# A change to a kernel

A Trainium2 kernel in Tile. Each change is traced through the code before it is run; then its result is given, and at the end why.

## The inputs

From the reference program:

~~~python
D_MODEL = 1024
BATCH = 1
SEQ = 1024
DEPTH = 1
N_MIXERS = 4
HEAD_DIM = 64
N_Q_HEADS = D_MODEL // HEAD_DIM
N_KV_HEADS = 4
GQA_GROUP = N_Q_HEADS // N_KV_HEADS
ATTN_Q_DIM = N_Q_HEADS * HEAD_DIM
ATTN_KV_DIM = N_KV_HEADS * HEAD_DIM
ATTN_IN_DIM = ATTN_Q_DIM + 2 * ATTN_KV_DIM
SWA_WINDOW = 128
SWA_BLOCK = 128
MOBA_BLOCK = 256
MOBA_TOP_K = 3
MOBA_Q_CHUNK = 64
GLA_HEADS = 4
GLA_KEY_DIM = D_MODEL // (2 * GLA_HEADS)
GLA_VAL_DIM = D_MODEL // GLA_HEADS
GLA_GATE_RANK = 16
GLA_GATE_TEMP = 16.0
GLA_IN_DIM = 2 * GLA_HEADS * GLA_KEY_DIM + 2 * GLA_HEADS * GLA_VAL_DIM + GLA_GATE_RANK
HGRN_EXPAND = 128
HGRN_HEADS = D_MODEL // HGRN_EXPAND
HGRN_KEY_DIM = HGRN_EXPAND
HGRN_VAL_DIM = D_MODEL // HGRN_HEADS
HGRN_IN_DIM = 4 * D_MODEL
LIN_CHUNK = 64
D_FF = ((8 * D_MODEL + 3 * 256 - 1) // (3 * 256)) * 256
RMS_EPS = 1e-6
kernel_name = 'hybrid_swa_moba_gla_hgrn2_trunk'
_drawn_inputs = setup_inputs
def setup_inputs(seed: int = 0) -> dict:
    key = jax.random.key(seed)
    ks = jax.random.split(key, 20)
    n_a, n_b, n_c, n_d = [(DEPTH - kind + N_MIXERS - 1) // N_MIXERS for kind in range(N_MIXERS)]
    def normal(k, shape):
        return jax.random.normal(k, shape, jnp.float32)
    def dense(k, shape, fan_in):
        return normal(k, shape) * (fan_in ** -0.5)
    def gain(k, shape):
        return 1.0 + 0.02 * normal(k, shape)
    return {
        'x': normal(ks[0], (BATCH, SEQ, D_MODEL)),
        'norm_mix': gain(ks[1], (DEPTH, D_MODEL)),
        'norm_ffn': gain(ks[2], (DEPTH, D_MODEL)),
        'swa_w_in': dense(ks[3], (n_a, D_MODEL, ATTN_IN_DIM), D_MODEL),
        'swa_sinks': 0.5 * normal(ks[4], (n_a, N_Q_HEADS)),
        'swa_w_out': dense(ks[5], (n_a, ATTN_Q_DIM, D_MODEL), ATTN_Q_DIM),
        'moba_w_in': dense(ks[6], (n_b, D_MODEL, ATTN_IN_DIM), D_MODEL),
        'moba_w_out': dense(ks[7], (n_b, ATTN_Q_DIM, D_MODEL), ATTN_Q_DIM),
        'gla_w_in': dense(ks[8], (n_c, D_MODEL, GLA_IN_DIM), D_MODEL),
        'gla_w_decay_up': dense(ks[9], (n_c, GLA_GATE_RANK, GLA_HEADS * GLA_KEY_DIM), GLA_GATE_RANK),
        'gla_b_decay': 0.1 * normal(ks[10], (n_c, GLA_HEADS * GLA_KEY_DIM)),
        'gla_out_norm': gain(ks[11], (n_c, GLA_VAL_DIM)),
        'gla_w_out': dense(ks[12], (n_c, GLA_HEADS * GLA_VAL_DIM, D_MODEL), GLA_HEADS * GLA_VAL_DIM),
        'hgrn_w_in': dense(ks[13], (n_d, D_MODEL, HGRN_IN_DIM), D_MODEL),
        'hgrn_lb_logits': 0.5 * normal(ks[14], (DEPTH, HGRN_HEADS * HGRN_KEY_DIM)),
        'hgrn_out_norm': gain(ks[15], (n_d, HGRN_VAL_DIM)),
        'hgrn_w_out': dense(ks[16], (n_d, HGRN_HEADS * HGRN_VAL_DIM, D_MODEL), HGRN_HEADS * HGRN_VAL_DIM),
        'ffn_w_gate_up': dense(ks[17], (DEPTH, D_MODEL, 2 * D_FF), D_MODEL),
        'ffn_w_down': dense(ks[18], (DEPTH, D_FF, D_MODEL), D_FF),
        'final_norm': gain(ks[19], (D_MODEL,)),
    }
def setup_inputs(seed=0):
    import zlib
    import numpy as np
    out = dict(_drawn_inputs(seed))
    spreads = {}
    factors = {'norm_mix': 5.393, 'norm_ffn': 3.905, 'final_norm': 22.731, 'swa_sinks': 33.859}
    for name, (base, spread) in spreads.items():
        noise = np.random.default_rng([zlib.crc32(name.encode()), seed]).standard_normal(out[name].shape)
        drawn = base * np.exp(spread * noise) if base else spread * noise
        out[name] = __import__('jax').numpy.asarray(drawn.astype(out[name].dtype))
    for name, factor in factors.items():
        out[name] = (out[name] * factor).astype(out[name].dtype)
    return out
~~~

## The kernel

This version passes the check below.

~~~python
from contextlib import ExitStack
import numpy as np
import concourse.bass as bass
import concourse.tile as tile
from concourse import mybir
from concourse._compat import with_exitstack
from concourse.masks import make_identity
F32 = mybir.dt.float32
F32R = mybir.dt.float32r
AF = mybir.ActivationFunctionType
ALU = mybir.AluOpType
PSUM = bass.MemoryType.PSUM
DRAM = bass.MemoryType.DRAM
P = 128
T = 1024
D = 1024
NT = T // P
NK = D // P
HD = 64
NH = 16
NKV = 4
G = NH // NKV
FF = 2816
NF = FF // P
EPS = 1e-6
NEG = -3.0e38
@with_exitstack
def trunk_kernel(
    ctx: ExitStack,
    tc: tile.TileContext,
    x: bass.AP,
    norm_mix: bass.AP,
    norm_ffn: bass.AP,
    w_in: bass.AP,
    sinks: bass.AP,
    w_out: bass.AP,
    w_gu: bass.AP,
    w_dn: bass.AP,
    norm_fin: bass.AP,
    out: bass.AP,
):
    nc = tc.nc
    x = x[0]
    w_in = w_in[0]
    w_out = w_out[0]
    w_gu = w_gu[0]
    w_dn = w_dn[0]
    out = out[0]
    def f(ap):
        return ap.bitcast(F32)
    def split(hi, lo, src, hi_eng, lo_eng):
        if hi_eng is nc.scalar:
            nc.scalar.activation(hi, src, AF.Copy)
        else:
            hi_eng.tensor_copy(hi, src)
        lo_eng.tensor_tensor(lo, src, f(hi), ALU.subtract)
    const = ctx.enter_context(tc.tile_pool(name="const", bufs=1))
    hpool = ctx.enter_context(tc.tile_pool(name="hpool", bufs=1))
    rows = ctx.enter_context(tc.tile_pool(name="rows", bufs=1, side="right", reuse_waits="tile"))
    wp = ctx.enter_context(tc.tile_pool(name="wp", bufs=3, side="right"))
    dram = ctx.enter_context(tc.tile_pool(name="scratch", bufs=1, space=DRAM))
    psg = ctx.enter_context(tc.tile_pool(name="psum_g", bufs=4, space=PSUM))
    psa = ctx.enter_context(tc.tile_pool(name="psum_a", bufs=4, space=PSUM))
    ident = const.tile([P, P], F32, name="ident")
    small = const.tile([P, 2 + 3 * NH + 8], F32, name="small")
    sink_bc, sink_sc, nslope = (small[:, 2 + i * NH : 2 + (i + 1) * NH] for i in range(3))
    qscale = small[:, 2 + 3 * NH :]
    HH = hpool.tile([P, 4, 2, NK, 2 * P], F32R, name="HH")
    q_dram = [[dram.tile([P, 4, G, P], F32, name=f"qs_{i}_{kv}") for kv in range(NKV)] for i in range(2)]
    x2_dram = [dram.tile([P, D], F32, name=f"x2s_{t}") for t in range(NT)]
    act_dram = [dram.tile([P, T], F32, name=f"act_{c}") for c in range(NF)]
    def hslot(t):
        return HH[:, t // 2], (t % 2) * P
    def o_slot(n, p):
        off = (n % 2) * P
        return HH[:, n // 2, :, p * G : (p + 1) * G, off : off + P]
    def row(name, tag):
        return rows.tile([P, D], F32, tag=tag, name=name, bufs={"xa": 4, "xb": 2, "wbc": 1}[tag])
    def stats(name):
        return rows.tile([P, 4], F32, tag="ssq", name=name, bufs=4)
    class Norm:
        def __init__(self, t, xt, w_row, key):
            self.t, self.xt, self.w_row, self.key = t, xt, w_row, key
        def scale(self, halves=False):
            key = f"{self.key}_{self.t}"
            self.xn = row(f"xn_{key}", "xb")
            ssq = stats(f"ssq_{key}")
            if halves:
                h = D // 2
                nc.scalar.activation(self.xn[:, :h], self.xt[:, :h], AF.Square, accum_out=ssq[:, 0:1])
                nc.vector.scalar_tensor_tensor(
                    self.xn[:, h:], self.xt[:, h:], 1.0, self.xt[:, h:], ALU.mult, ALU.mult, accum_out=ssq[:, 3:4]
                )
                nc.gpsimd.tensor_tensor(ssq[:, 0:1], ssq[:, 0:1], ssq[:, 3:4], ALU.add)
            else:
                nc.scalar.activation(self.xn, self.xt, AF.Square, accum_out=ssq[:, 0:1])
            nc.gpsimd.tensor_scalar(ssq[:, 1:2], ssq[:, 0:1], 1.0 / D, EPS, ALU.mult, ALU.add)
            nc.gpsimd.tensor_tensor(ssq[:, 2:3], ssq[:, 1:2], small[:, 0:1], ALU.pow)
            self.r = ssq[:, 2:3]
        def apply(self, parts=1):
            w = D // parts
            for i in range(parts):
                s = slice(i * w, i * w + w)
                nc.vector.scalar_tensor_tensor(
                    self.xn[:, s], self.xt[:, s], self.r, self.w_row[:, s], ALU.mult, ALU.mult
                )
        def transpose(self):
            self.pts = []
            for b in range(2):
                pt = psa.tile([P, 4, P], F32, tag="a", name=f"pt_{self.key}_{self.t}_{b}")
                for i in range(4):
                    k = 4 * b + i
                    nc.tensor.transpose(pt[:, i, :], self.xn[:, k * P : (k + 1) * P], ident)
                self.pts.append(pt)
        def store(self):
            slot, off = hslot(self.t)
            for b in range(2):
                hi = slot[:, 0, 4 * b : 4 * b + 4, off : off + P]
                lo = slot[:, 1, 4 * b : 4 * b + 4, off : off + P]
                split(hi, lo, self.pts[b], nc.scalar, nc.vector)
    class Weights:
        def __init__(self):
            self.jobs, self.nl, self.ns, self.lo = [], 0, 0, {}
            self.target, self.held = 0, False
        def add(self, key, shape, loader, lo_eng, alloc=None):
            alloc = alloc or (lambda shape, name: wp.tile(shape, F32R, tag="wc", name=name, bufs=3))
            self.jobs.append((key, shape, loader, lo_eng, alloc))
        def load(self, upto):
            while self.nl < min(upto, len(self.jobs)):
                key, shape, loader, _, _ = self.jobs[self.nl]
                raw = wp.tile([P] + shape, F32, tag="raw", name=f"raw_{key}", bufs=3)
                loader(raw)
                self.lo[self.nl] = raw
                self.nl += 1
        def split(self, upto):
            while self.ns < min(upto, len(self.jobs)):
                self.load(self.ns + 1)
                key, shape, _, lo_eng, alloc = self.jobs[self.ns]
                w = alloc([P, 2] + shape, f"wc_{key}")
                split(w[:, 0], w[:, 1], self.lo[self.ns], nc.scalar, lo_eng)
                self.lo[self.ns] = w
                self.ns += 1
                self.load(self.ns + 3)
        def want(self, upto):
            self.target = max(self.target, upto)
            if not self.held:
                self.split(self.target)
        def get(self, i):
            self.split(i + 1)
            return self.lo[i]
    W = Weights()
    def cols(src, c0, cn=P):
        def go(raw):
            nc.sync.dma_start(raw, src[:, c0 : c0 + cn].rearrange("(k p) n -> p k n", p=P))
        return go
    def wo_rows(c, nh, raw):
        p, g = c // G, c % G
        for par in range(2):
            r0 = ((2 * p + par) * G + g) * HD
            nc.sync.dma_start(
                raw[par * HD : (par + 1) * HD],
                w_out[r0 : r0 + 2 * HD, nh * 512 : nh * 512 + 512].rearrange("(c d) n -> d c n", d=HD),
            )
    for half in range(2):
        for i in range(10):
            c0 = D + i * P if i < 2 else (i - 2) * P
            W.add(f"c{half}_{i}", [NK, P], cols(w_in, c0), nc.gpsimd)
    def add_wo(key, c, nh, eng, alloc=None):
        jobs[key, c // 2] = len(W.jobs)
        W.add(f"{key}_{nh}_{c}", [2, 512], lambda raw: wo_rows(c, nh, raw), eng, alloc)
    jobs = {}
    for nh in range(2):
        for c in range(0, 8, 2):
            add_wo(f"o0{nh}", c, nh, nc.gpsimd)
    for key, engs in (("oA", (nc.gpsimd, nc.gpsimd)), ("oB", (nc.vector, nc.gpsimd))):
        for c in range(0, 8, 2):
            for nh in range(2):
                add_wo(f"{key}{nh}", c, nh, engs[nh])
    class Stream:
        def __init__(self, gen):
            self.gen, self.late, self.done = gen, [], False
        def tick(self):
            ready = [e for e in self.late if e[0] <= 0]
            self.late = [[e[0] - 1, e[1]] for e in self.late if e[0] > 0]
            for e in ready:
                e[1]()
        def run(self, n):
            for _ in range(n):
                try:
                    delayed = next(self.gen)
                except StopIteration:
                    self.done = True
                    break
                if delayed:
                    self.late.append([6, delayed])
                self.tick()
        def finish(self):
            while not self.done:
                self.run(1)
            for e in self.late:
                e[1]()
            self.late = []
    def gemm_steps(ps, wc, half, ahead, delayed):
        hh = HH[:, 2 * half : 2 * half + 2]
        n = 0
        for k in range(NK):
            for wl, hl in ((0, 0), (0, 1), (1, 0)):
                nc.tensor.matmul(
                    ps, wc[:, wl, k], hh[:, :, hl, k, :], start=(n == 0), stop=(n == 3 * NK - 1)
                )
                n += 1
                if n == 8:
                    ahead()
                yield delayed if n == 3 * NK else None
    vpool_cm = tc.tile_pool(name="vpool", bufs=1)
    vpool = vpool_cm.__enter__()
    VV = vpool.tile([P, NT, 2, 4, HD], F32R, name="VV")
    kpool_cm = tc.tile_pool(name="kpool", bufs=1, side="right")
    kpool = kpool_cm.__enter__()
    KH = kpool.tile([P, NKV, T], F32R, name="KH")
    KL = kpool.tile([P, NKV, T], F32R, name="KL")
    early_cm = tc.tile_pool(name="early", bufs=1)
    early = early_cm.__enter__()
    new_qst = [lambda name: early.tile([P, 2, 4, P], F32R, tag="qst", name=name, bufs=2)]
    def slope(h):
        return float(np.exp2(np.float32(-8.0 * (h + 1) / NH)))
    def qkv_steps(half):
        for i in range(10):
            ts_ = slice(half * 512, half * 512 + 512)
            j = half * 10 + i
            wc = W.get(j)
            ps = psg.tile([P, 512], F32, tag="g", name=f"pc_{half}_{i}")
            def evac(i=i, ps=ps, ts_=ts_):
                if i < 2:
                    for par in range(2):
                        r = slice(par * HD, par * HD + HD)
                        r2 = slice((1 - par) * HD, (1 - par) * HD + HD)
                        kv = 2 * i + par
                        nc.scalar.activation(KH[r, kv, ts_], ps[r], AF.Copy)
                        nc.vector.tensor_tensor(KL[r, kv, ts_], ps[r], f(KH[r, kv, ts_]), ALU.subtract)
                        nc.sync.dma_start(f(KH[r2, kv, ts_]), f(KH[r, kv, ts_]))
                        nc.sync.dma_start(f(KL[r2, kv, ts_]), f(KL[r, kv, ts_]))
                    return
                kv, gp = (i - 2) // 2, (i - 2) % 2
                qst = new_qst[0](f"qst_{half}_{i}")
                pv = ps.rearrange("p (n q) -> p n q", n=4)
                qsc = qscale[:, i - 2 : i - 1]
                nc.scalar.activation(qst[:, 0], pv, AF.Copy, scale=qsc)
                nc.vector.scalar_tensor_tensor(qst[:, 1], pv, qsc, f(qst[:, 0]), ALU.mult, ALU.subtract)
                for gi in range(2):
                    src = f(qst[gi * HD : (gi + 1) * HD])
                    for hl in range(2):
                        row = hl if kv % 2 == 0 else 1 - hl
                        dst = q_dram[half][kv][row * HD : (row + 1) * HD, :, gp * 2 + gi]
                        nc.sync.dma_start(dst, src[:, hl])
            yield from gemm_steps(ps, wc, half, lambda j=j: W.want(j + 3), evac)
    manual = tc.manual_schedule()
    manual.__enter__()
    xts = {}
    def load_x(t):
        xts[t] = row(f"x_{t}", "xa")
        nc.sync.dma_start(xts[t], x[t * P : (t + 1) * P, :])
    wbc = row("wbc_mix", "wbc")
    wv = early.tile([P, 2, NK, 256], F32R, name="wv")
    wv_raw = [wp.tile([P, 4, 256], F32, tag="raw", name=f"wv_raw_{i}", bufs=3) for i in range(2)]
    def load_wv(k2):
        nc.sync.dma_start(
            wv_raw[k2],
            w_in[k2 * 512 : k2 * 512 + 512, 1280:1536].rearrange("(k p) n -> p k n", p=P),
        )
    load_x(0)
    nc.scalar.dma_start(wbc, norm_mix[0].partition_broadcast(P))
    load_wv(0)
    load_x(1)
    load_wv(1)
    load_x(2)
    load_x(3)
    nc.sync.dma_start(sink_bc, sinks[0].partition_broadcast(P))
    W.load(3)
    make_identity(nc, ident)
    nc.gpsimd.memset(small[:, 0:1], -0.5)
    warm = psa.tile([P, 4, P], F32, tag="a", name="warm")
    for i in range(24):
        nc.tensor.transpose(warm[:, i % 4, :], ident, ident)
    norms = {}
    def wv_hi(k2):
        s = slice(4 * k2, 4 * k2 + 4)
        nc.scalar.activation(wv[:, 0, s], wv_raw[k2], AF.Copy)
    def wv_lo(k2, eng):
        s = slice(4 * k2, 4 * k2 + 4)
        eng.tensor_tensor(wv[:, 1, s], wv_raw[k2], f(wv[:, 0, s]), ALU.subtract)
    vps = {}
    def v_mm(t, part, order):
        slot, off = hslot(t)
        if part == 0:
            vps[t] = psg.tile([P, 4, HD], F32, tag="g", name=f"pv_{t}")
        seq = [(0, hl, 4 * kh + k) for kh in range(2) for hl in range(2) for k in range(4)]
        seq += [(1, 0, k) for k in range(NK)]
        for n, (wl, hl, k) in list(enumerate(seq))[order]:
            nc.tensor.matmul(
                vps[t], slot[:, hl, k, off : off + P], wv[:, wl, k], start=(n == 0), stop=(n == 3 * NK - 1)
            )
    def v_evac(t):
        vt = VV[:, t].rearrange("p a (b c) d -> p a b c d", b=2)
        pv = vps[t].rearrange("p (a b) d -> p a b d", a=2)
        for par in range(2):
            nc.scalar.activation(vt[:, :, par, par, :], pv[:, :, par, :], AF.Copy)
        for par in range(2):
            nc.vector.tensor_tensor(
                vt[:, :, par, 1 - par, :], pv[:, :, par, :], f(vt[:, :, par, par, :]), ALU.subtract
            )
    def n_scale(t, **k):
        norms[t] = Norm(t, xts[t], wbc, "a")
        norms[t].scale(**k)
    n_scale(0, halves=True)
    nc.vector.tensor_copy(wv[:, 0, :4], wv_raw[0])
    norms[0].apply(parts=2)
    load_x(4)
    norms[0].transpose()
    wv_lo(0, nc.gpsimd)
    n_scale(1)
    norms[0].store()
    wv_hi(1)
    norms[1].apply()
    load_x(5)
    wv_lo(1, nc.vector)
    n_scale(2)
    for t in range(1, 4):
        cut = 16 if t == 1 else 12
        v_mm(t - 1, 0, slice(0, cut))
        norms[t].transpose()
        norms[t].store()
        n_scale(t + 2)
        norms[t + 1].apply()
        if t + 5 < NT:
            load_x(t + 5)
        v_mm(t - 1, 1, slice(cut, 24))
        v_evac(t - 1)
        if t > 1:
            W.split(t - 1)
    v_mm(3, 0, slice(0, 24))
    v_evac(3)
    for b in range(8):
        for gi in range(2):
            nc.gpsimd.memset(qscale[gi * HD : (gi + 1) * HD, b : b + 1], HD**-0.5 / slope(2 * b + gi))
    for h in range(NH):
        nc.gpsimd.memset(nslope[:, h : h + 1], -slope(h))
    s0 = Stream(qkv_steps(0))
    for t in range(4, NT):
        s0.run(12)
        norms[t].transpose()
        norms[t].store()
        if t + 2 < NT:
            n_scale(t + 2)
        if t + 1 < NT:
            norms[t + 1].apply()
        s0.run(12)
        v_mm(t, 0, slice(0, 24))
        s0.run(4)
        v_evac(t)
    early_cm.__exit__(None, None, None)
    att_cm = tc.tile_pool(name="att", bufs=2)
    att = att_cm.__enter__()
    new_qst[0] = lambda name: row(name, "xa").bitcast(F32R).rearrange("p (a n q) -> p a n q", a=2, n=4)
    dist = att.tile([P, 2 * P], F32, name="dist", bufs=1)
    junk = att.tile([P, 512], mybir.dt.bfloat16, name="junk", bufs=1)
    def make_tables():
        nc.gpsimd.iota(
            dist, [[-1, 2 * P]], base=P, channel_multiplier=1, allow_small_or_imprecise_dtypes=True
        )
        nc.gpsimd.affine_select(dist, dist, [[-1, 2 * P]], ALU.is_ge, -NEG, base=P, channel_multiplier=1)
        nc.gpsimd.affine_select(dist, dist, [[1, 2 * P]], ALU.is_gt, -NEG, base=0, channel_multiplier=-1)
        for h in range(NH):
            nc.gpsimd.tensor_scalar(
                sink_sc[:, h : h + 1], sink_bc[:, h : h + 1], 1.0 / slope(h), 0.0, ALU.mult, ALU.add
            )
    class Unit:
        def __init__(self, u):
            self.n, self.kv = u // NKV, u % NKV
            self.key = f"{self.n}_{self.kv}"
            self.p, self.par = self.kv // 2, self.kv % 2
            self.rows = slice(self.par * HD, self.par * HD + HD)
            self.orow = slice((1 - self.par) * HD, (1 - self.par) * HD + HD)
            self.b0 = 0 if self.n else P
        def load(self):
            self.qt = att.tile([P, G, P], F32R, tag="qt", name=f"qt_{self.key}", bufs=2)
            nc.sync.dma_start(f(self.qt), q_dram[self.n // 4][self.kv][:, self.n % 4])
        def scores(self):
            n, kv, b0, key = self.n, self.kv, self.b0, self.key
            w0 = max(n - 1, 0) * P
            win = slice(w0, w0 + 2 * P)
            nw = 2 * P - b0
            self.tt = att.tile([P, G, 2 * P], F32, tag="t", name=f"t_{key}", bufs=3)
            self.st = att.tile([P, 6, G], F32, tag="st", name=f"st_{key}", bufs=4)
            st = self.st
            for gp in range(2):
                ps = psa.tile([P, 2, 2 * P], F32, tag="a", name=f"s_{key}_{gp}")
                for i in range(2):
                    g = gp * 2 + i
                    nc.tensor.matmul(ps[:, i], self.qt[:, g], KH[:, kv, win], start=True, stop=False)
                    nc.tensor.matmul(ps[:, i], self.qt[:, g], KL[:, kv, win], start=False, stop=True)
                gs = slice(gp * 2, gp * 2 + 2)
                for i in range(2):
                    g = gp * 2 + i
                    h = kv * G + g
                    nc.vector.tensor_tensor_reduce(
                        self.tt[:, g, b0:], ps[:, i, :nw], dist[:, b0:], scale=1.0,
                        scalar=sink_sc[:, h : h + 1], op0=ALU.subtract, op1=ALU.max, accum_out=st[:, 0, g : g + 1],
                    )
                hs = slice(kv * G + gp * 2, kv * G + gp * 2 + 2)
                nc.vector.tensor_tensor(st[:, 1, gs], st[:, 0, gs], nslope[:, hs], ALU.mult)
        def exps(self):
            st, b0 = self.st, self.b0
            for g in range(G):
                nc.scalar.activation(
                    self.tt[:, g, b0:], self.tt[:, g, b0:], AF.Exp, bias=st[:, 1, g : g + 1],
                    scale=slope(self.kv * G + g),
                    accum_out=st[:, 3, g : g + 1],
                )
            sk = sink_bc[:, self.kv * G : (self.kv + 1) * G]
            nc.gpsimd.tensor_tensor(st[:, 2], sk, st[:, 1], ALU.add)
            nc.scalar.activation(st[:, 4], st[:, 2], AF.Exp)
        def normalise(self):
            st, b0 = self.st, self.b0
            nc.vector.tensor_tensor(st[:, 5], st[:, 3], st[:, 4], ALU.add)
            nc.vector.reciprocal(st[:, 2], st[:, 5])
            for g in range(G):
                nc.gpsimd.tensor_scalar(
                    self.tt[:, g, b0:], self.tt[:, g, b0:], st[:, 2, g : g + 1], 0.0, ALU.mult, ALU.add
                )
        def transpose(self):
            self.pts, self.prs = [], []
            for b in (0, 1) if self.n else (1,):
                pt = psa.tile([P, G, P], F32, tag="a", name=f"pt_{self.key}_{b}")
                for g in range(G):
                    nc.tensor.transpose(pt[:, g], self.tt[:, g, b * P : (b + 1) * P], ident)
                self.pts.append((pt, b))
        def split_p(self):
            for pt, b in self.pts:
                pr = att.tile([P, 2, G, P], F32R, tag="pr", name=f"pr_{self.key}_{b}", bufs=3)
                split(pr[:, 0], pr[:, 1], pt, nc.scalar, nc.vector)
                self.prs.append((pr, self.n - 1 + b))
        def values(self):
            self.po = psa.tile([P, G, P], F32, tag="a", name=f"po_{self.key}")
            cnt = 0
            for pr, blk in self.prs:
                for hl in range(2):
                    nc.tensor.matmul(
                        self.po,
                        VV[:, blk, self.p].rearrange("p (a b) d -> p a b d", a=2)[:, self.par],
                        pr[:, hl],
                        start=(cnt == 0),
                        stop=(cnt == 2 * len(self.prs) - 1),
                    )
                    cnt += 1
        def store_hi(self):
            slot = o_slot(self.n, self.p)
            nc.scalar.activation(slot[self.rows, 0], self.po[self.rows], AF.Copy)
        def store_lo(self):
            slot = o_slot(self.n, self.p)
            rows, orow = self.rows, self.orow
            nc.vector.tensor_tensor(slot[rows, 1], self.po[rows], f(slot[rows, 0]), ALU.subtract)
            nc.vector.tensor_tensor(slot[rows, 1], f(slot[rows, 1]), self.po[orow], ALU.add)
    units = [Unit(u) for u in range(32)]
    make_tables()
    nrun = 0
    while not s0.done:
        s0.run(6)
        if nrun == 4:
            units[0].load()
        nrun += 1
    s0.finish()
    class Queue:
        def __init__(self):
            self.now, self.at = 0, []
        def put(self, when, step):
            self.at.append((self.now + when, len(self.at), step))
        def tick(self):
            self.now += 1
            ready = [e for e in self.at if e[0] <= self.now]
            self.at = [e for e in self.at if e[0] > self.now]
            for e in sorted(ready, key=lambda e: e[:2]):
                e[2]()
        def flush(self):
            while self.at:
                self.tick()
    def v4(ap):
        return ap.rearrange("p (k n) -> p k n", k=4)
    xr, xn, st2 = {}, {}, {}
    def load_rows(t):
        xr[t] = xn[t] = row(f"xr_{t}", "xb" if t in (4, 5) else "xa")
        st2[t] = stats(f"ssq_b_{t}")
        nc.sync.dma_start(xr[t], x[t * P : (t + 1) * P, :])
    def add_x(t, nh, ps):
        s = slice(nh * 512, nh * 512 + 512)
        nc.vector.tensor_tensor(xr[t][:, s], ps, xr[t][:, s], ALU.add)
    def square(t, nh, ps):
        s = slice(nh * 512, nh * 512 + 512)
        nc.scalar.activation(ps if t > 5 else junk, xr[t][:, s], AF.Square, accum_out=st2[t][:, nh : nh + 1])
        if nh:
            nc.scalar.dma_start(x2_dram[t], xr[t])
    def rstd(t):
        st = st2[t]
        nc.gpsimd.tensor_scalar(st[:, 2:3], st[:, 0:1], 1.0 / D, EPS, ALU.mult, ALU.add)
        nc.gpsimd.tensor_scalar(st[:, 3:4], st[:, 1:2], 1.0 / D, st[:, 2:3], ALU.mult, ALU.add)
        nc.gpsimd.tensor_tensor(st[:, 2:3], st[:, 3:4], small[:, 0:1], ALU.pow)
    def apply(t):
        if t > 5:
            xn[t] = row(f"xn_b_{t}", "xa")
        nc.vector.scalar_tensor_tensor(xn[t], xr[t], st2[t][:, 2:3], wbc, ALU.mult, ALU.mult)
    def n_block(j, b):
        lo, up = slice(0, 512), slice(512, 1024)
        rows_, s = {"al": (0, lo), "au": (0, up), "bu": (1, up), 1: (0, lo), 3: (1, lo), 2: (1, up), 4: (0, up)}[b]
        src = t2_rows(j) if b == 2 else xn[2 * j + rows_][:, s]
        n = slice(j * P, j * P + P)
        a_, b_ = slice(0, P), slice(P, 2 * P)
        dst = {
            "al": lambda: HH[:, j, :, :4, a_], "au": lambda: HH[:, j, :, 4:, a_], "bu": lambda: HH[:, j, :, 4:, b_],
            3: lambda: HH[:, j, :, :4, b_], 1: lambda: HT[5][:, :, :, n], 2: lambda: HT[6][:, :, :, n],
            4: lambda: HT[4][:, :, :, n],
        }[b]()
        pt = psa.tile([P, 4, P], F32, tag="a", name=f"pt_b_{j}_{b}")
        for i in range(4):
            nc.tensor.transpose(pt[:, i, :], src[:, i * P : (i + 1) * P], ident)
        nc.scalar.activation(dst[:, 0], pt, AF.Copy)
        lows[j, b] = dst, pt
    lows = {}
    def n_low(j, b):
        dst, pt = lows.pop((j, b))
        nc.vector.tensor_tensor(dst[:, 1], pt, f(dst[:, 0]), ALU.subtract)
    def n_both(j, b):
        n_block(j, b)
        n_low(j, b)
    def t2_rows(j):
        return (xr[6] if j == 3 else xn[2 * j + 1])[:, 512:]
    def n_sum(j, b, eng):
        xa, xb = xn[2 * j], xn[2 * j + 1]
        al, au, bl, bu, t2 = xa[:, :512], xa[:, 512:], xb[:, :512], xb[:, 512:], t2_rows(j)
        dst, p, q = {1: (al, bl, al), 3: (bl, bu, bl), 2: (t2, bu, al), 4: (au, au, t2)}[b]
        eng.tensor_tensor(dst, p, q, ALU.subtract)
    extra = {}
    def att_iter(i, stream, per):
        a, b, c, d = (units[i - k] if 0 <= i - k < 32 else None for k in range(4))
        if i + 1 < 32:
            units[i + 1].load()
        n0 = per // 3
        n1 = (per - n0) // 2
        def more(k):
            for fn in extra.get((i, k), ()):
                fn()
        W.held = True
        if a:
            a.scores()
        if d:
            d.store_lo()
        more(0)
        stream.run(n0)
        if a:
            a.exps()
        if b:
            b.transpose()
        if a:
            a.normalise()
        if b:
            b.split_p()
        more(1)
        W.split(W.target)
        stream.run(n1)
        if c:
            c.values()
            c.store_hi()
        more(2)
        stream.run(per - n0 - n1)
        W.held = False
    s1 = Stream(qkv_steps(1))
    for i in range(16):
        att_iter(i, s1, 15)
    s1.finish()
    def wo_step_mm(pss, wt, half, c, nh, ci):
        p, g = c // G, c % G
        n = 0
        for i in range(4):
            o = o_slot(4 * half + i, p)
            for a, b in ((0, 0), (0, 1), (1, 0)):
                nc.tensor.matmul(
                    pss[i], o[:, a, g], wt[:, b, ci], start=(c == 0 and n % 3 == 0), stop=(c == 7 and n % 3 == 2)
                )
                n += 1
                yield n
    def out0_steps():
        for nh in range(2):
            pss = [psg.tile([P, 512], F32, tag="g", name=f"mo_0_{nh}_{i}") for i in range(4)]
            for c2 in range(4):
                j = 20 + nh * 4 + c2
                wt = W.get(j)
                for ci in range(2):
                    c = 2 * c2 + ci
                    for n in wo_step_mm(pss, wt, 0, c, nh, ci):
                        t = n // 3 - 1
                        if ci == 0 and n == 8:
                            W.want(j + 3)
                        if c == 3 and nh == 0 and n % 3 == 0:
                            load_rows(t)
                        if c == 7 and n % 3 == 0:
                            add_x(t, nh, pss[t])
                            yield lambda t=t, nh=nh, ps=pss[t]: square(t, nh, ps)
                        else:
                            yield None
        load_rows(4)
        load_rows(5)
        pss = [psg.tile([P, 512], F32, tag="g", name=f"mo_1_{i}") for i in range(4)]
        for c2 in range(4):
            for nh in range(2):
                j = 28 + c2 * 2 + nh
                wt = W.get(j)
                for ci in range(2):
                    c = 2 * c2 + ci
                    for i in range(2):
                        o = o_slot(4 + i, c // G)
                        ps = pss[2 * i + nh]
                        for n, (a, b) in enumerate(((0, 0), (0, 1), (1, 0))):
                            nc.tensor.matmul(
                                ps, o[:, a, c % G], wt[:, b, ci],
                                start=(c == 0 and n == 0), stop=(c == 7 and n == 2),
                            )
                            if ci == 0 and i == 1 and n == 1:
                                W.want(j + 3)
                            if c == 7 and n == 2:
                                add_x(4 + i, nh, ps)
                                yield lambda i=i, nh=nh, ps=ps: square(4 + i, nh, ps)
                            else:
                                yield None
    raw_jobs, raws = [], {}
    class Raw:
        n = 0
        @staticmethod
        def load(upto):
            while Raw.n < min(upto, len(raw_jobs)):
                key, go = raw_jobs[Raw.n]
                raws[key] = gp.tile([P, 1024], F32, tag="raw", name="raw_" + "_".join(map(str, key)), bufs=5)
                go(raws[key])
                Raw.n += 1
        @staticmethod
        def done(key):
            raws.pop(key)
            Raw.freed += 1
            Raw.load(Raw.freed + 5)
        freed = 0
    def add_raw_gu(g, kh):
        c0 = (g % 2) * FF + (g // 2) * 2 * P
        def go(raw):
            src = w_gu[kh * 512 : kh * 512 + 512, c0 : c0 + 2 * P]
            nc.sync.dma_start(raw.rearrange("p (k n) -> p k n", k=4), src.rearrange("(k p) n -> p k n", p=P))
        raw_jobs.append((("g", g, kh), go))
    def add_raw_act(c):
        raw_jobs.append((("a", c), lambda raw: nc.sync.dma_start(raw, act_dram[c])))
    def add_raw_dn(c):
        raw_jobs.append((("d", c), lambda raw: nc.sync.dma_start(raw, w_dn[c * P : (c + 1) * P, :])))
    NG = NF
    for g in range(NG):
        add_raw_gu(g, 0)
        add_raw_gu(g, 1)
    for c in range(NF):
        add_raw_act(c)
        add_raw_dn(c)
    s2 = Stream(out0_steps())
    wbc = None
    def ev(i, k, *fns):
        extra.setdefault((i, k), []).extend(fns)
    def load_wbc():
        nonlocal wbc
        wbc = row("wbc_ffn", "wbc")
        nc.sync.dma_start(wbc, norm_ffn[0].partition_broadcast(P))
    def swap_gp():
        nonlocal gp
        kpool_cm.__exit__(None, None, None)
        gp = ctx.enter_context(tc.tile_pool(name="gp", bufs=1, side="right", reuse_waits="tile"))
    gp = None
    ev(17, 0, load_wbc)
    ev(30, 0, lambda: rstd(0), lambda: rstd(1))
    ev(30, 1, lambda: apply(0))
    ev(30, 2, lambda: apply(1))
    ev(31, 0, lambda: rstd(2), lambda: rstd(3))
    ev(31, 1, lambda: apply(2))
    ev(31, 2, lambda: apply(3))
    ev(32, 0, swap_gp, lambda: n_both(0, "al"))
    ev(32, 1, lambda: n_both(0, "au"))
    ev(32, 2, lambda: n_both(0, "bu"))
    ev(33, 0, lambda: n_both(1, "al"))
    ev(33, 1, lambda: n_both(1, "au"), lambda: Raw.load(1))
    ev(33, 2, lambda: n_both(1, "bu"))
    for b in (1, 3, 2, 4):
        ev(33, 1, lambda b=b: n_sum(0, b, nc.gpsimd))
        ev(34, 1, lambda b=b: n_sum(1, b, nc.gpsimd))
    ev(34, 1, lambda: Raw.load(2))
    for i in range(16, 35):
        att_iter(i, s2, 15)
    s2.finish()
    att_cm.__exit__(None, None, None)
    vpool_cm.__exit__(None, None, None)
    ht_cm = tc.tile_pool(name="ht", bufs=1, reuse_waits="tile")
    ht = ht_cm.__enter__()
    HT = {i: ht.tile([P, 2, 4, 512], F32R, name=f"HT{i}") for i in (6, 5, 4)}
    def moving(i, hl, k, j0, j1):
        if i in HT:
            return v4(HT[i][:, hl, k])[:, j0:j1]
        par, k0 = {1: (0, 0), 2: (0, 4), 3: (1, 4), 7: (1, 0)}[i]
        return HH[:, j0:j1, hl, k0 + k, par * P : par * P + P]
    ws_made, ws_pair = 0, None
    W_LAST = len(W.jobs)
    ob_done = 0
    def new_ws(name):
        nonlocal ws_made, ws_pair
        m = ws_made % 9
        ws_made += 1
        if m < 3:
            return wp.tile([P, 2, 4, P], F32R, tag="raw", name=f"ws_{name}", bufs=3)
        if m % 2:
            ws_pair = wp.tile([P, 2, 2, 4, P], F32R, tag="wc", name=f"ws2_{name}", bufs=3)
            return ws_pair[:, 0]
        return ws_pair[:, 1]
    def ws_free(a):
        m = a % 9
        last = a - 9 if m < 3 or m % 2 == 0 else a - 8
        if last >= 0:
            return seq[last] in done
        return W.ns >= W_LAST - 2 + a if a < 3 else ob_done >= W_LAST - 2 + (a - 3) // 2
    order = (1, 6, 5, 7, 2, 4, 3)
    seq = [(0, 6), (0, 1), (0, 5), (0, 4), (1, 1), (1, 5), (0, 2), (0, 7), (0, 3)]
    seq += [(1, i) for i in (6, 2, 7, 4, 3)]
    head = [("h", *seq[i]) for i in range(6)] + [("l", *seq[i]) for i in range(4)]
    head += [("g", 0, 2), ("g", 0, 7), ("l", 1, 1), ("l", 1, 5), ("g", 0, 3)]
    head += [("g", 1, i) for i in (6, 2, 7, 4, 3)]
    for g in range(2, NG):
        seq += [(g, i) for i in order]
        head += [("g", g, i) for i in order]
    ws, sums, done = {}, {}, set()
    def new_sum(g, i):
        sums[g, i] = gp.tile([P, 4, P], F32, tag="sum", name=f"sum_{g}_{i}", bufs=4)
        return sums[g, i]
    def prep(item):
        steps = []
        g, i = item
        name = f"{g}_{i}"
        lk, hk = ("g", g, 0), ("g", g, 1)
        def blk(r, j):
            return v4(raws[lk if r == 0 else hk])[:, :, j * P : j * P + P]
        def tt(i, a, b, op):
            def go():
                x, y = a(), b()
                nc.gpsimd.tensor_tensor(new_sum(g, i), x, y, op)
            made.add((g, i))
            steps.append(go)
        if i in (5, 6) and (g, 1) not in made:
            tt(1, lambda: blk(0, 1), lambda: blk(1, 1), ALU.add)
        if i == 6:
            tt(2, lambda: sums[g, 1], lambda: blk(0, 0), ALU.subtract)
        elif i == 7:
            tt(3, lambda: blk(0, 0), lambda: blk(0, 1), ALU.subtract)
        elif i == 3:
            tt(4, lambda: blk(1, 0), lambda: sums[g, 2], ALU.subtract)
        src = {
            1: lambda: blk(0, 0), 2: lambda: blk(1, 0), 4: lambda: blk(1, 1),
            5: lambda: sums[g, 1], 6: lambda: sums[g, 2], 7: lambda: sums[g, 3], 3: lambda: sums[g, 4],
        }[i]
        def hi():
            ws[item] = w = new_ws(name)
            nc.scalar.activation(w[:, 0], src(), AF.Copy)
        def lo():
            w = ws[item]
            nc.vector.tensor_tensor(w[:, 1], src(), f(w[:, 0]), ALU.subtract)
            if i == 7:
                Raw.done(lk)
            if i == 3:
                Raw.done(hk)
        return steps + [hi, lo]
    made = set()
    nprep = 0
    def prep_more(n, spread):
        nonlocal nprep
        while n and nprep < len(seq) and ws_free(nprep):
            steps = prep(seq[nprep])
            for i, st in enumerate(steps):
                Q.put(1 + i * spread // len(steps), st)
            nprep += 1
            n -= 1
    Q = Queue()
    banks, p1s, us, gates, ups = {}, {}, {}, {}, {}
    def act_tile(g, f_):
        kp, u = g // 2, g % 2
        store = ups if u else gates
        if (kp, f_) not in store:
            store[kp, f_] = row(f"{'up' if u else 'gate'}_{kp}_{f_}", "xb" if u else "xa")
        return store[kp, f_]
    def finish(g, f_, half, ps=None):
        kp, u = g // 2, g % 2
        s = slice(half * 512, half * 512 + 512)
        gate = gates[kp, f_] if u else act_tile(g, f_)
        if u == 0:
            nc.scalar.activation(gate[:, s], gate[:, s] if ps is None else ps, AF.Silu)
            return
        if ps is None:
            nc.gpsimd.tensor_tensor(gate[:, s], gate[:, s], ups[kp, f_][:, s], ALU.mult)
        else:
            nc.vector.tensor_tensor(gate[:, s], gate[:, s], ps, ALU.mult)
        acts[kp, f_] = acts.get((kp, f_), 0) + 1
        if acts[kp, f_] == 2:
            nc.sync.dma_start(act_dram[2 * kp + f_], gate)
    acts = {}
    def after(g, i):
        def p1():
            p1s[g] = gp.tile([P, 512], F32, tag="p1", name=f"p1_{g}", bufs=1)
            nc.scalar.activation(p1s[g], banks[g, "A"], AF.Copy)
        def u(n):
            if n == 0:
                us[g] = row(f"u_{g}", "wbc")
            nc.vector.tensor_tensor(us[g][:, n * 512 : n * 512 + 512], banks[g, "B"], p1s[g], ALU.add)
        def c(bank, n, f_, half):
            dst = act_tile(g, f_)[:, half * 512 : half * 512 + 512]
            nc.vector.tensor_tensor(dst, banks[g, bank], us[g][:, n * 512 : n * 512 + 512], ALU.add)
        if i == 1:
            Q.put(4, p1)
            if g == 0:
                Q.put(6, lambda: u(0))
        elif i == 6:
            if g:
                Q.put(4, lambda: u(0))
        elif i == 7:
            Q.put(4, lambda: u(1))
            Q.put(8, lambda: c("C", 1, 1, 1))
            Q.put(12, lambda: finish(g, 1, 1))
            if g == 0:
                Q.put(13, lambda: c("D", 1, 1, 0))
                Q.put(16, lambda: finish(g, 1, 0))
        elif i == 2:
            Q.put(6, lambda: finish(g, 0, 0, banks[g, "A"]))
        elif i == 4:
            if g:
                Q.put(4, lambda: c("D", 1, 1, 0))
                Q.put(8, lambda: finish(g, 1, 0))
        elif i == 3:
            Q.put(4, lambda: c("C", 0, 0, 1))
            Q.put(8, lambda: finish(g, 0, 1))
    BANK = {1: ("A", psg, "g"), 2: ("A", psg, "g"), 6: ("B", psa, "a"), 7: ("B", psa, "a"),
            5: ("C", psg, "g"), 3: ("C", psg, "g"), 4: ("D", psa, "a")}
    def product(part, g, i):
        letter, pool, tag = BANK[i]
        first = i not in (2, 7, 3)
        if first and part != "l":
            banks[g, letter] = pool.tile([P, 512], F32, tag=tag, name=f"gu_{g}_{letter}")
        ps, w = banks[g, letter], ws[g, i]
        j0, j1 = {"g": (0, 4), "h": (0, 3), "l": (3, 4)}[part]
        n = 0
        for k in range(4):
            for wl, hl in ((0, 0), (0, 1), (1, 0)):
                nc.tensor.matmul(
                    v4(ps)[:, j0:j1], w[:, wl, k], moving(i, hl, k, j0, j1),
                    start=(first and part != "l" and n == 0), stop=(n == 11), skip_group_check=True,
                )
                n += 1
                Q.tick()
    opss = [psg.tile([P, 512], F32, tag="g", name=f"mo_2_{i}") for i in range(4)]
    def o_mm(i, c, nh, wt):
        o = o_slot(6 + i, c // G)
        for n, (a, b) in enumerate(((0, 0), (0, 1), (1, 0))):
            nc.tensor.matmul(
                opss[2 * i + nh], o[:, a, c % G], wt[:, b, c % 2],
                start=(c == 0 and n == 0), stop=(c == 7 and n == 2),
            )
            Q.tick()
    def o_products():
        nonlocal ob_done
        for c2 in range(3):
            for nh in range(2):
                j = 36 + 2 * c2 + nh
                wt = W.get(j)
                for ci in range(2):
                    for i in range(2):
                        o_mm(i, 2 * c2 + ci, nh, wt)
                        if ci == 0 and i == 1:
                            W.want(j + 3)
                ob_done = j + 1
                prep_more(2, 8)
        wts = [W.get(42), W.get(43)]
        for i in range(2):
            for nh in range(2):
                for c in (6, 7):
                    o_mm(i, c, nh, wts[nh])
            prep_more(2, 8)
        ob_done = 44
    def at(when, fn, *a):
        Q.put(when, lambda: fn(*a))
    for j, when in ((0, (2, 6, 10, 14)), (1, (20, 24, 28, 32))):
        for b, w in zip((1, 3, 2, 4), when):
            at(w, n_both, j, b)
    at(1, rstd, 4)
    at(2, rstd, 5)
    at(8, apply, 4)
    at(16, apply, 5)
    at(18, load_rows, 6)
    at(19, load_rows, 7)
    at(24, Raw.load, 3)
    at(44, Raw.load, 4)
    at(64, Raw.load, 5)
    for b, w in (("al", 36), ("au", 40), ("bu", 44), (1, 50), (2, 56), (3, 62), (4, 68)):
        at(w, n_both, 2, b)
    for b, w in ((1, 45), (3, 46), (2, 47), (4, 48)):
        at(w, n_sum, 2, b, nc.vector if b < 3 else nc.gpsimd)
    for i, nh, w in ((0, 0, 80), (0, 1, 86), (1, 0, 92), (1, 1, 98)):
        at(w, add_x, 6 + i, nh, opss[2 * i + nh])
        at(w + 2, square, 6 + i, nh, opss[2 * i + nh])
    at(89, rstd, 6)
    at(101, rstd, 7)
    at(99, apply, 6)
    at(106, apply, 7)
    at(108, n_both, 3, "al")
    at(111, n_both, 3, "au")
    at(119, n_sum, 3, 1, nc.vector)
    at(120, n_block, 3, "bu")
    at(121, n_sum, 3, 3, nc.gpsimd)
    at(121, n_sum, 3, 2, nc.vector)
    at(122, n_low, 3, "bu")
    at(123, n_sum, 3, 4, nc.vector)
    for b, w in ((1, 126), (2, 131), (3, 136), (4, 141)):
        at(w, n_both, 3, b)
    slots = {}
    def h_slot(par, k0):
        return [HH[:, j, :, k0 : k0 + 4, par * P : par * P + P] for j in range(4)]
    slots[1], slots[2], slots[4], slots[5] = h_slot(0, 0), h_slot(0, 4), h_slot(1, 0), h_slot(1, 4)
    def d_steps(c, j):
        key = ("a" if j < 2 else "d", c)
        def src():
            return v4(raws[key][:, (j % 2) * 512 : (j % 2) * 512 + 512])
        def hi():
            if c in (0, 3):
                slots.setdefault(c % 7, []).append(new_ws(f"d_{c}_{j}"))
            nc.scalar.activation(slots[c % 7][j][:, 0], src(), AF.Copy)
        def lo():
            w = slots[c % 7][j]
            nc.vector.tensor_tensor(w[:, 1], src(), f(w[:, 0]), ALU.subtract)
            if j % 2:
                Raw.done(key)
        return [hi, lo]
    D_FIRST = {
        6: ((0, 0),), 5: ((0, 1), (1, 0)), 4: ((0, 2), (1, 1)), 3: ((0, 3), (1, 2)), 2: ((1, 3), (2, 0)),
        1: ((2, 1), (2, 2)), 0: ((2, 3),),
    }
    def d_prep(left):
        for c, j in D_FIRST[left]:
            for i, st in enumerate(d_steps(c, j)):
                Q.put(1 + 3 * i, st)
    o_products()
    for n, item in enumerate(head):
        if Q.now >= 96 + 48:
            prep_more(2, 11)
        product(*item)
        if item[0] != "h":
            done.add(item[1:])
            after(*item[1:])
        left = len(head) - 1 - n
        if left < 7:
            d_prep(left)
    Q.flush()
    ht_cm.__exit__(None, None, None)
    accp = ctx.enter_context(tc.tile_pool(name="accp", bufs=1, reuse_waits="tile"))
    acc = [accp.tile([P, D], F32, name=f"acc_{t}") for t in range(NT)]
    slots[6] = [accp.tile([P, 2, 4, P], F32R, name=f"dx_{i}") for i in range(4)]
    wbc = row("wbc_fin", "wbc")
    for t in range(NT):
        nc.sync.dma_start(acc[t], x2_dram[t])
    nc.sync.dma_start(wbc, norm_fin.partition_broadcast(P))
    fin = {}
    def final_norm(t, nh):
        if nh == 0:
            fin[t] = stats(f"ssq_f_{t}"), row(f"sq_{t}", "xb")
        st, y = fin[t]
        a = acc[t]
        if t < NT - 1:
            if nh == 1:
                nc.scalar.activation(y, a, AF.Square, accum_out=st[:, 0:1])
                nc.gpsimd.tensor_scalar(st[:, 3:4], st[:, 0:1], 1.0 / D, EPS, ALU.mult, ALU.add)
                nc.gpsimd.tensor_tensor(st[:, 2:3], st[:, 3:4], small[:, 0:1], ALU.pow)
                if t > 0:
                    final_store(t - 1)
            return
        s = slice(nh * 512, nh * 512 + 512)
        nc.scalar.activation(row(f"junk_{nh}", "xa")[:, :512], a[:, s], AF.Square, accum_out=st[:, nh : nh + 1])
        if nh == 0:
            nc.gpsimd.tensor_scalar(st[:, 2:3], st[:, 0:1], 1.0 / D, EPS, ALU.mult, ALU.add)
            final_store(t - 1)
        nc.vector.tensor_tensor(y[:, s], a[:, s], wbc[:, s], ALU.mult)
        if nh == 0:
            return
        nc.gpsimd.tensor_scalar(st[:, 3:4], st[:, 1:2], 1.0 / D, st[:, 2:3], ALU.mult, ALU.add)
        nc.gpsimd.tensor_tensor(st[:, 2:3], st[:, 3:4], small[:, 0:1], ALU.pow)
        nc.vector.tensor_scalar(y[:, :512], y[:, :512], st[:, 2:3], None, ALU.mult)
        nc.sync.dma_start(out[t * P : (t + 1) * P, :512], y[:, :512])
        nc.scalar.activation(y[:, 512:], y[:, 512:], AF.Copy, scale=st[:, 2:3])
        nc.scalar.dma_start(out[t * P : (t + 1) * P, 512:], y[:, 512:])
    def final_store(t):
        nc.vector.tensor_tensor(acc[t], acc[t], wbc, ALU.mult)
        nc.scalar.activation(acc[t], acc[t], AF.Copy, scale=fin[t][0][:, 2:3])
        nc.sync.dma_start(out[t * P : (t + 1) * P, :], acc[t])
    ROUNDS = (3, 3, 4, 3, 3, 3, 3)
    c0 = 0
    for r, size in enumerate(ROUNDS):
        cs = range(c0, c0 + size)
        c0 += size
        if r + 1 < len(ROUNDS):
            more = [st for c in range(c0, c0 + ROUNDS[r + 1]) for j in range(4) for st in d_steps(c, j)]
            for i, st in enumerate(more):
                Q.put(1 + i * (48 * size - 8) // len(more), st)
        for t in range(NT):
            for nh in range(2):
                pool, tag = (psg, "g") if nh else (psa, "a")
                ps = pool.tile([P, 512], F32, tag=tag, name=f"d_{r}_{t}_{nh}")
                s = slice(nh * 512, nh * 512 + 512)
                n = 0
                for c in cs:
                    sl = slots[c % 7]
                    a_, d_ = sl[t % 2], sl[2 + nh]
                    for a, b in ((0, 0), (0, 1), (1, 0)):
                        nc.tensor.matmul(
                            v4(ps), a_[:, a, t // 2], d_[:, b],
                            start=(n == 0), stop=(n == 3 * size - 1),
                        )
                        n += 1
                        Q.tick()
                def add(r=r, t=t, nh=nh, s=s, ps=ps):
                    nc.vector.tensor_tensor(acc[t][:, s], ps, acc[t][:, s], ALU.add)
                    if r == len(ROUNDS) - 1:
                        final_norm(t, nh)
                if t == NT - 1 and r == len(ROUNDS) - 1:
                    add()
                else:
                    Q.put(4, add)
    Q.flush()
    manual.__exit__(None, None, None)
_INS = [
    "x", "norm_mix", "norm_ffn", "swa_w_in", "swa_sinks", "swa_w_out", "ffn_w_gate_up", "ffn_w_down", "final_norm",
]
_OUTS = [((1, 1024, 1024), "float32")]
def kernel(**inputs):
    import numpy as _np
    import concourse.bacc as _bacc
    import concourse.tile as _tile
    from concourse import mybir as _mybir
    from concourse.bass_utils import run_bass_kernel_spmd as _run
    nc = _bacc.Bacc("TRN2", target_bir_lowering=False, num_devices=1)
    arrays, args = {}, []
    for name in _INS:
        a = _np.ascontiguousarray(inputs[name])
        arrays[f"in_{name}_dram"] = a
        args.append(nc.dram_tensor(f"in_{name}_dram", a.shape, _mybir.dt.from_np(a.dtype), kind="ExternalInput").ap())
    for i, (shape, dtype) in enumerate(_OUTS):
        dt = _mybir.dt.from_np(_np.dtype(dtype))
        args.append(nc.dram_tensor(f"out_{i}_dram", shape, dt, kind="ExternalOutput").ap())
    with _tile.TileContext(nc) as tc:
        trunk_kernel(tc, *args)
    r = _run(nc, [arrays], core_ids=[0])
    return r.results[0]["out_0_dram"]
~~~

## The check

Each version is built for the chip and then run in the instruction-level simulator with its race detector on. The run must end, and the outputs must be finite and agree with the reference within bounds. A version can fail by a data race, a semaphore race, a deadlock, NaN or inf, wrong values, a read of memory that it has not written, or a refusal by the build. The simulator fills memory that was never written with NaN and refuses most reads of bytes that still belong to an earlier tile. Tile gives a tile its slot at its first write; tiles of one tag take their slots in the order in which the code first writes them, while other ready work may be reordered; a deadlock over slots is found when the kernel is built. The race detector takes semaphore waits and drains, with what follows from them, as order. Queue order serves between TensorE's matmuls and transposes, except in the row-tile case below; on another engine it does not order a compute instruction's write after an earlier compute instruction's read, whatever the distance. It also counts as data races, when nothing orders them, two engines on one PSUM bank and 32-partition quadrant, reads included; two matmuls from different row tiles of one tiling mode into one bank and quadrant; and two Pool instructions in which different Q7 cores both read or both write the same 16 partitions, the cores being counted from each operand's start partition. A wait on an engine's compute instruction covers its earlier compute instructions. Most reads of SBUF or PSUM bytes last written under another tensor's name are refused, padding included.

## Change 1, to the kernel above

~~~diff
--- before.py
+++ after.py
@@ -172,7 +172,7 @@
     for nh in range(2):
         for c in range(0, 8, 2):
             add_wo(f"o0{nh}", c, nh, nc.gpsimd)
-    for key, engs in (("oA", (nc.gpsimd, nc.gpsimd)), ("oB", (nc.vector, nc.gpsimd))):
+    for key, engs in (("oA", (nc.vector, nc.gpsimd)), ("oB", (nc.vector, nc.gpsimd))):
         for c in range(0, 8, 2):
             for nh in range(2):
                 add_wo(f"{key}{nh}", c, nh, engs[nh])
@@ -383,8 +383,12 @@
             self.orow = slice((1 - self.par) * HD, (1 - self.par) * HD + HD)
             self.b0 = 0 if self.n else P
         def load(self):
-            self.qt = att.tile([P, G, P], F32R, tag="qt", name=f"qt_{self.key}", bufs=2)
-            nc.sync.dma_start(f(self.qt), q_dram[self.n // 4][self.kv][:, self.n % 4])
+            if self.kv % 2 == 0:
+                both = row(f"qt_{self.key}", "xb")
+                for u in (self, units[self.n * NKV + self.kv + 1]):
+                    o = u.par * G * P
+                    u.qt = both[:, o : o + G * P].bitcast(F32R).rearrange("p (g q) -> p g q", g=G)
+                    nc.sync.dma_start(f(u.qt), q_dram[u.n // 4][u.kv][:, u.n % 4])
         def scores(self):
             n, kv, b0, key = self.n, self.kv, self.b0, self.key
             w0 = max(n - 1, 0) * P
@@ -541,8 +545,8 @@
     extra = {}
     def att_iter(i, stream, per):
         a, b, c, d = (units[i - k] if 0 <= i - k < 32 else None for k in range(4))
-        if i + 1 < 32:
-            units[i + 1].load()
+        if i + 2 < 32:
+            units[i + 2].load()
         n0 = per // 3
         n1 = (per - n0) // 2
         def more(k):
@@ -606,8 +610,6 @@
                             yield lambda t=t, nh=nh, ps=pss[t]: square(t, nh, ps)
                         else:
                             yield None
-        load_rows(4)
-        load_rows(5)
         pss = [psg.tile([P, 512], F32, tag="g", name=f"mo_1_{i}") for i in range(4)]
         for c2 in range(4):
             for nh in range(2):
@@ -683,15 +685,16 @@
     ev(31, 0, lambda: rstd(2), lambda: rstd(3))
     ev(31, 1, lambda: apply(2))
     ev(31, 2, lambda: apply(3))
-    ev(32, 0, swap_gp, lambda: n_both(0, "al"))
+    ev(32, 0, lambda: load_rows(4), lambda: load_rows(5), swap_gp, lambda: n_both(0, "al"))
     ev(32, 1, lambda: n_both(0, "au"))
     ev(32, 2, lambda: n_both(0, "bu"))
     ev(33, 0, lambda: n_both(1, "al"))
     ev(33, 1, lambda: n_both(1, "au"), lambda: Raw.load(1))
     ev(33, 2, lambda: n_both(1, "bu"))
     for b in (1, 3, 2, 4):
-        ev(33, 1, lambda b=b: n_sum(0, b, nc.gpsimd))
-        ev(34, 1, lambda b=b: n_sum(1, b, nc.gpsimd))
+        eng = nc.vector if b < 3 else nc.gpsimd
+        ev(33, 1, lambda b=b, eng=eng: n_sum(0, b, eng))
+        ev(34, 1, lambda b=b, eng=eng: n_sum(1, b, eng))
     ev(34, 1, lambda: Raw.load(2))
     for i in range(16, 35):
         att_iter(i, s2, 15)
~~~

### Trace

1. The hunks in order.
 - Job list: the "oA" nh=0 low parts move from `nc.gpsimd` to `nc.vector` (tag "wc").
 - `Unit.load`: the private `qt` tile in `att` goes. An even-kv unit takes one row of tag "xb" ([128, 1024] F32, two slots) and loads two units' queries from `q_dram`.
 - `att_iter`: the prefetch distance becomes `units[i + 2]`.
 - `out0_steps`: `load_rows(4)` and `load_rows(5)` leave.
 - `ev(32, 0, ...)`: they arrive there, before `swap_gp`.
 - `n_sum` for blocks 1 and 2 of pairs 0 and 1 moves to VectorE.

2. Low parts on VectorE. `split(w[:, 0], w[:, 1], self.lo[self.ns], nc.scalar, lo_eng)` issues `lo_eng.tensor_tensor(lo, src, f(hi), ALU.subtract)`. Both inputs are SBUF tiles over all 128 partitions, starting in one quadrant. "oB" nh=0 already names `nc.vector` as its engine, and the operand shapes are [128, 2, 512] alike. Tile generates the cross-engine waits on `hi`. This is legal.

3. Shape and type of the new operand. `G * P` = 512, and `o = u.par * G * P` is 0 for kv 0 and 2, and 512 for kv 1 and 3. The two halves fill the 1024-column row exactly. `.bitcast(F32R).rearrange("p (g q) -> p g q", g=G)` gives [128, 4, 128], and the source `q_dram[...][kv][:, n % 4]` is [128, 4, 128]. The bytes are again put in place by a DMA through `f(...)`, as the removed line did. Size and dtype hold.

4. Does every unit get a `qt`? `units[0].load()` covers 0 and 1. `att_iter(0)` loads unit 2, so 2 and 3; `att_iter(1)` calls unit 3, which has odd kv and does nothing; `att_iter(2)` covers 4 and 5; `att_iter(28)` covers 30 and 31. Unit i is scored in iteration i, so all 32 are assigned in time.

5. Slots of "xb". The earlier holders `xn_a_6` and `xn_a_7` are last read by `norms[6].transpose()` and `norms[7].transpose()`, both before the first query load. Pair 0/1 takes one slot and 2/3 the other. Pair 4/5 comes at iteration 2, after `scores` of unit 1 in iteration 1. Pair 30/31 is last read at iteration 31. `xr_4` and `xr_5` come at iteration 32, where the other holder, 28/29, was finished at iteration 29. Each reuse follows the old tile's last reader in the code, so no slot cycle appears.

6. Are `xr[4]` and `xr[5]` ready for `add_x(4 + i, nh, ps)`? The first half of `out0_steps` is 2·4·2·12 = 192 steps and the second is 96. The first c == 7, n == 2 falls at 192 + 72 + 6 + 3 = 273. Iteration 32 begins after 16·15 = 240 steps and iteration 34 after 270. The loads at (32, 0) come first in program order, so this one closes.

7. The data behind the loads is the next question: is each `q_dram` region written, in program order, before it is read? The writers are the DMAs `nc.sync.dma_start(dst, src[:, hl])` in `evac`, with `kv, gp = (i - 2) // 2, (i - 2) % 2`. Therefore kv 0 needs i = 2 and 3, and kv 1 needs i = 4 and 5. Each i takes 24 steps, and `evac` runs about six ticks after its last step through `self.late.append([6, delayed])`.
 - Half 1: units 16 and 17 load at iteration 14, after 14·15 = 210 steps of `s1`. kv 1 ends at step 144 and is evacuated near 150, so it is written. Units 18 and 19 load at iteration 16, after `s1.finish()`. Half 1 is sound.
 - Half 0: units 2 and 3 load in `att_iter(0)`, after `s0.finish()`. Units 0 and 1 load inside the `s0` loop and need a count.

8. The count for units 0 and 1. The loop over t = 4..7 runs 12 + 12 + 4 = 28 steps each, 112 in all. Then `while not s0.done:` runs 6 at a time, and `if nrun == 4: units[0].load()` is tested after the fifth run: 112 + 30 = 142 steps.
 - kv 0: i = 3 ends at step 96 and is evacuated near 103. It is written, which was all the old load of unit 0 required.
 - kv 1, gp 0: i = 4 ends at step 120 and is evacuated near 127. It is written.
 - kv 1, gp 1: i = 5 occupies steps 121 to 144. At step 142 its last matmuls have not even been emitted, and its `evac` comes near step 150.
 So `both`'s second half is loaded from `q_dram[0][1][:, 0]`, of which columns g = 2 and 3, written only by `dst = q_dram[half][kv][row * HD : (row + 1) * HD, :, gp * 2 + gi]` with gp = 1, have no earlier writer. The tile `qs_0_1` is a fresh scratch tensor in DRAM with `bufs=1`, so nothing else filled those bytes.

9. Could a schedule rescue it? Tile derives dependencies from program order. The read precedes the write, so it becomes a write-after-read: the later store waits for the load, not the reverse. Unit 1 has no second load, since `att_iter(0)` asks for unit 2 only. Removing the old `units[i + 1].load()` took away the load of unit 1 that came after `s0.finish()`. The fault is certain.

10. What follows. The DMA reads never-written DRAM, which the simulator holds as NaN. Were it allowed through, unit 1's scores for heads 6 and 7 would be NaN and spread through `tensor_tensor_reduce` and `Exp`.

11. The remaining hunk, `n_sum` on VectorE. All operands are SBUF slices of rows over the same 128 partitions. The chain 1, 3, 2, 4 keeps its program order, with `bl` and `t2` handed between VectorE and GpSimd under Tile's waits. The default `eng=eng` binds the right engine per lambda. Nothing fails here.

12. Weighing. The slot reuse, prefetch and engine moves hold. The paired load of unit 1 at step 142 reads half of its kv 1 queries about eight steps before their store is emitted, on every schedule. The first failure expected is a read of never-written memory at that DMA; the alternative is the same fault reported as NaN on the way.

Verdict before the run: it reads memory that it has not written, or goes out of bounds (chance of passing: 3 in 100).

### Result

The version produced NaN or inf.

~~~text
NonfiniteError: qs_0_1_79 has 32768 nan elements, 50%
~~~

## Trying a fix

Step 8 of the trace found this fault. The refused source is `q_dram[0][1]`, named `qs_0_1`; the read takes 128·4·128 = 65536 elements, and its unwritten columns g = 2 and 3 are the 32768, 50%. The repair tried here puts `units[0].load()` after the `evac` of i = 5.

~~~diff
--- before.py
+++ after.py
@@ -471,5 +471,5 @@
     while not s0.done:
         s0.run(6)
-        if nrun == 4:
+        if nrun == 6:
             units[0].load()
         nrun += 1
~~~

Step 144 ends i = 5; its entry starts at 6, is lowered first in that same step's tick, and runs in step 150. The load now follows 112 + 7·6 = 154 steps, so all four stores that fill block 0 of `qs_0_1` come first; `nrun == 5` would give 148. The stream has 240 steps, so the load is still reached before `att_iter(0)`. Slots keep their order. The remaining risk is a fault in the later "xb" reuse that this one hid. Chance of passing: 88 in 100.

The patched version passed the check.

The run confirms that with the load after 154 steps the check passes; the patched version was not run on a chip. This cures the fault, keeps every part of the change, and gives up 12 steps of prefetch for units 0 and 1. Calling `units[0].load()` after `s0.finish()` would also do. The forecast's "all four stores that fill block 0" is false: i = 4 and i = 5 issue four each, eight in all.

## Why change 1 failed

The deciding rule is that Tile takes dependencies from program order, so a store emitted after the load waits for it and cannot supply it. The NaN fill is the simulator's.

In the passing kernel unit 0 read only kv 0, complete by step 102, and unit 1 was loaded by `units[i + 1].load()` after `s0.finish()`.

A chip would be harmed too (not run): the load would read whatever `qs_0_1` held before, and unit 1's heads 6 and 7 would be wrong.

The trace in hindsight. The cause was right; the form was not. Step 8 decided it. The recount agrees: load at 142, evacuations at 102, 126 and 150.

Step 12's "The first failure expected is a read of never-written memory at that DMA" is false in form: the simulator reported NaN in `qs_0_1`, the alternative that step 12 also names.

The result agrees with step 9, that no schedule puts the store first, and with step 10 on the fill. The 50% confirms that i = 4 was already stored. The low parts on VectorE, the slot reuse, the later `load_rows` and the `n_sum` engines of steps 2, 5, 6 and 11 stand in the patched version, which passed.

To carry over. When a change makes one load fetch for a second consumer as well, count again, for every added source region, the step at which its last delayed store is emitted against the step of the load, because Tile orders a store emitted later after the read.
